# A change to a kernel

A Trainium2 kernel in Tile. Each change is traced through the code before it is run; then its result is given, and at the end why.

## The inputs

From the reference program:

~~~python
D_MODEL = 2048
BATCH = 1
SEQ = 256
DEPTH = 2
DIFF_HEADS = 8
DIFF_HEAD_DIM = 64
DIFF_WIDTH = DIFF_HEADS * 2 * DIFF_HEAD_DIM
PARTIAL_ROPE_DIM = DIFF_HEAD_DIM // 4
MLA_HEADS = 8
MLA_Q_RANK = 512
MLA_KV_RANK = 256
MLA_NOPE_DIM = 128
MLA_ROPE_DIM = 64
MLA_V_DIM = 128
MLA_WIDTH = MLA_HEADS * MLA_V_DIM
IN_SIZES = (DIFF_WIDTH, DIFF_WIDTH, DIFF_WIDTH, MLA_Q_RANK, MLA_KV_RANK, MLA_ROPE_DIM, D_MODEL, D_MODEL)
IN_COLS = 3 * DIFF_WIDTH + MLA_Q_RANK + MLA_KV_RANK + MLA_ROPE_DIM + 2 * D_MODEL
D_FF = -((-8 * D_MODEL) // (3 * 256)) * 256
PLE_DIM = 256
ROPE_THETA = 500000.0
Q_BLOCK = 128
NORM_EPS = 1e-6
SUBLN_EPS = 1e-5
kernel_name = 'hybrid_diffattn_mla_gated_encoder'
_drawn_inputs = setup_inputs
def setup_inputs(seed: int = 0) -> dict:
    key = jax.random.key(seed)
    ks = iter(jax.random.split(key, 32))
    f32 = jnp.float32
    def w(shape, fan_in):
        return jax.random.normal(next(ks), shape, f32) * (fan_in ** -0.5)
    def gain(shape):
        return 1.0 + 0.02 * jax.random.normal(next(ks), shape, f32)
    x = jax.random.normal(next(ks), (BATCH, SEQ, D_MODEL), f32)
    p = jax.random.normal(next(ks), (DEPTH, BATCH, SEQ, PLE_DIM), f32)
    offsets = jax.random.randint(next(ks), (BATCH, 1), 0, SEQ, dtype=jnp.int32)
    positions = jnp.arange(SEQ, dtype=jnp.int32)[None, :] + offsets
    return {
        'x': x,
        'p': p,
        'positions': positions,
        'g_mix': gain((DEPTH, D_MODEL)),
        'w_in': w((DEPTH, D_MODEL, IN_COLS), D_MODEL),
        'lambda_q1': 0.1 * jax.random.normal(next(ks), (DEPTH, DIFF_HEAD_DIM), f32),
        'lambda_k1': 0.1 * jax.random.normal(next(ks), (DEPTH, DIFF_HEAD_DIM), f32),
        'lambda_q2': 0.1 * jax.random.normal(next(ks), (DEPTH, DIFF_HEAD_DIM), f32),
        'lambda_k2': 0.1 * jax.random.normal(next(ks), (DEPTH, DIFF_HEAD_DIM), f32),
        'g_subln': gain((DEPTH, 2 * DIFF_HEAD_DIM)),
        'g_q_latent': gain((DEPTH, MLA_Q_RANK)),
        'w_q_up': w((DEPTH, MLA_Q_RANK, MLA_HEADS * (MLA_NOPE_DIM + MLA_ROPE_DIM)), MLA_Q_RANK),
        'g_kv_latent': gain((DEPTH, MLA_KV_RANK)),
        'w_kv_up': w((DEPTH, MLA_KV_RANK, MLA_HEADS * (MLA_NOPE_DIM + MLA_V_DIM)), MLA_KV_RANK),
        'w_branch_diff': w((DEPTH, DIFF_WIDTH, D_MODEL), DIFF_WIDTH),
        'w_branch_mla': w((DEPTH, MLA_WIDTH, D_MODEL), MLA_WIDTH),
        'w_out': w((DEPTH, D_MODEL, D_MODEL), D_MODEL),
        'g_ffn': gain((DEPTH, D_MODEL)),
        'w_gate_up': w((DEPTH, D_MODEL, 2 * D_FF), D_MODEL),
        'w_down': w((DEPTH, D_FF, D_MODEL), D_FF),
        'w_ple_in': w((DEPTH, PLE_DIM, D_MODEL), PLE_DIM),
        'g_ple': gain((DEPTH, D_MODEL)),
        'w_ple_gate': w((DEPTH, D_MODEL, D_MODEL), D_MODEL),
        'g_final': gain((D_MODEL,)),
    }
def setup_inputs(seed=0):
    import zlib
    import numpy as np
    out = dict(_drawn_inputs(seed))
    spreads = {}
    factors = {'g_mix': 3.196,
     'g_subln': 5.048,
     'g_q_latent': 8.0,
     'g_kv_latent': 8.0,
     'g_ffn': 3.364,
     'g_ple': 153.422,
     'g_final': 23.891}
    for name, (base, spread) in spreads.items():
        noise = np.random.default_rng([zlib.crc32(name.encode()), seed]).standard_normal(out[name].shape)
        drawn = base * np.exp(spread * noise) if base else spread * noise
        out[name] = jnp.asarray(drawn.astype(out[name].dtype))
    for name, factor in factors.items():
        out[name] = (out[name] * factor).astype(out[name].dtype)
    return out
~~~

## The kernel

This version passes the check below.

~~~python
import itertools
import math
from contextlib import ExitStack
import numpy as np
import concourse.bass as bass
import concourse.tile as tile
from concourse import mybir
from concourse._compat import with_exitstack
from concourse.masks import make_identity
F32 = mybir.dt.float32
F32R = mybir.dt.float32r
I32 = mybir.dt.int32
AF = mybir.ActivationFunctionType
ALU = mybir.AluOpType
AX = mybir.AxisListType
P = 128
T = 256
DM = 2048
NC = DM // P
DEPTH = 2
DH = 8
MH = 8
QR = 512
KVR = 256
DFF = 5632
NF = DFF // P
PLE = 256
THETA = 500000.0
EPS = 1e-6
SUB_EPS = 1e-5
MLA_SCALE = (128 + 64) ** -0.5
FF_PARTS = ((0, 14), (14, 28), (28, 44))
PT = 8
W_BUFS = 4
WARM = 8
NO_SYNC = mybir.DependencyInfo(mybir.DependencyClass.NoSync, mybir.DependencyReason.DATA)
TWO_PI = 2.0 * math.pi
C1 = 6.28125
C2 = float(np.float32(math.floor((TWO_PI - C1) * 2.0**20) / 2.0**20))
C3 = float(np.float32(TWO_PI - C1 - C2))
ROUND = 12582912.0
PI_IN = float(np.nextafter(np.float32(math.pi), np.float32(0)))
@with_exitstack
def encoder(ctx, tc, x, p, positions, cols, lams, wq, wk, wv, wcq, wckv, wkr, wga, wgb,
            w_q_up, w_kn, w_v, w_bd, w_bm, w_out, w_gate, w_up, w_down, w_pin, w_pg, rope_c, out):
    nc = tc.nc
    V, A, PE = nc.vector, nc.scalar, nc.tensor
    PSUM = bass.MemoryType.PSUM
    pool = lambda name, bufs=1, **k: ctx.enter_context(tc.tile_pool(name=name, bufs=bufs, **k))
    const = pool("const")
    wts = pool("wts")
    tmp = pool("tmp")
    stat = pool("stat")
    ps_mm = pool("ps_mm", 3, space=PSUM)
    ps_s = pool("ps_s", 3, space=PSUM)
    ps_at = pool("ps_at", 2, space=PSUM)
    def scratch(tag, bufs, n=T):
        return tmp.tile([P, n], F32, tag=tag, name=tag, bufs=bufs)
    def bank(ps=ps_at, tag="at", name="at", shape=(P, 2 * T)):
        return ps.tile(list(shape), F32, tag=tag, name=name)
    def tt(o, a, b, op):
        return V.tensor_tensor(out=o, in0=a, in1=b, op=op)
    def stt(o, a, s, b, op0, op1):
        return V.scalar_tensor_tensor(out=o, in0=a, scalar=s, in1=b, op0=op0, op1=op1)
    def ts(o, a, s1, s2, op0, op1=ALU.bypass):
        return V.tensor_scalar(out=o, in0=a, scalar1=s1, scalar2=s2, op0=op0, op1=op1)
    ua = [const.tile([P, 2 * T], F32R, name=f"ua{j}") for j in range(NC)]
    ub = [const.tile([P, 2 * T], F32R, name=f"ub{j}") for j in range(NC)]
    fb = [const.tile([P, 2, T], F32, name=f"fb{j}") for j in range(8)]
    fc = [const.tile([P, 2, T], F32, name=f"fc{j}") for j in range(2)]
    def fa(j, dt=F32):
        return const.tile([P, 2, T], dt, tag=f"fa{j}", name=f"fa{j}")
    xT = const.tile([P, NC, T], F32, name="xT")
    gcol = const.tile([P, cols.shape[1]], F32, name="gcol")
    rc = const.tile([P, rope_c.shape[1]], F32, name="rc")
    nc.scalar.dma_start(gcol, cols)
    off = {}
    at = 0
    for name, n in COLS:
        off[name] = at
        at += n
    def g(name, i=0):
        return gcol[:, off[name] + i : off[name] + i + 1]
    ident = const.tile([P, P], F32, name="ident")
    make_identity(nc, ident)
    ones = const.tile([P, P], F32, name="ones")
    V.memset(ones, 1.0)
    nc.gpsimd.dma_start(rc, rope_c)
    swap = rc[:, 4 : 4 + P]
    aside = [fa(j) for j in range(5)]
    posi = aside[0][:, 0, :].bitcast(I32)
    posf = aside[0][:, 1, :]
    nc.gpsimd.dma_start(posi, positions.to_broadcast([P, T]))
    def tables():
        V.tensor_copy(posf, posi)
        got = []
        for i, name in enumerate("pm"):
            ang, k, r, a = (aside[j + i][:, m, :] for j in (1, 3) for m in range(2))
            ts(ang, posf, rc[:, 2 * i : 2 * i + 1], None, ALU.mult)
            ts(k, ang, 1.0 / TWO_PI, ROUND, ALU.mult, ALU.add)
            ts(k, k, ROUND, None, ALU.subtract)
            stt(r, k, -C1, ang, ALU.mult, ALU.add)
            stt(r, k, -C2, r, ALU.mult, ALU.add)
            stt(r, k, -C3, r, ALU.mult, ALU.add)
            ts(r, r, PI_IN, -PI_IN, ALU.min, ALU.max)
            stt(a, r, -1.0, r, ALU.mult, ALU.min)
            ts(a, a, math.pi / 2, None, ALU.add)
            cs = const.tile([P, T], F32, name="cos_" + name)
            sn = const.tile([P, T], F32, name="sin_" + name)
            A.activation(cs, a, AF.Sin)
            A.activation(sn, r, AF.Sin)
            ts(sn, sn, rc[:, 2 * i + 1 : 2 * i + 2], None, ALU.mult)
            got += [cs, sn]
        return got
    neg_lam = const.tile([P, DEPTH], F32, name="neg_lam")
    gsub = const.tile([P, DEPTH], F32, name="gsub")
    lam_s = const.tile([P, DEPTH, 2], F32, name="lam_s")
    def lambdas():
        lam_in = fb[1].rearrange("p l (f d) -> p l f d", f=4)
        nc.gpsimd.dma_start(lam_in, lams.to_broadcast([P, DEPTH * 256]).rearrange("p (l f d) -> p l f d", l=DEPTH, f=4))
        for i in range(DEPTH):
            lam_init = 0.8 - 0.6 * math.exp(-0.3 * i)
            pr = fb[2][:, i, :128].rearrange("p (f d) -> p f d", f=2)
            tt(pr, lam_in[:, i, 0:2, :], lam_in[:, i, 2:4, :], ALU.mult)
            V.tensor_reduce(out=lam_s[:, i, :], in_=pr, axis=AX.X, op=ALU.add)
            A.activation(lam_s[:, i, :], lam_s[:, i, :], AF.Exp)
            tt(neg_lam[:, i : i + 1], lam_s[:, i, 1:2], lam_s[:, i, 0:1], ALU.subtract)
            ts(neg_lam[:, i : i + 1], neg_lam[:, i : i + 1], -lam_init, None, ALU.add)
            ts(gsub[:, i : i + 1], g("g_subln", i), 1.0 - lam_init, None, ALU.mult)
    def piece(src, n):
        w = wts.tile([P, PT * P], F32, tag="w32", name="w32", bufs=W_BUFS)
        hi = wts.tile([P, PT * P], F32R, tag="whi", name="whi", bufs=3)
        lo = wts.tile([P, PT * P], F32R, tag="wlo", name="wlo", bufs=3)
        m = n * P
        dst = w[:, :m]
        if len(src.shape) == 3:
            dst = dst.rearrange("p (a b) -> p a b", a=src.shape[1])
        nc.sync.dma_start(dst, src)
        last_split[:] = A.activation(hi[:, :m], w[:, :m], AF.Copy), tt(lo[:, :m], w[:, :m], hi[:, :m].bitcast(F32), ALU.subtract)
        if chores:
            with after_splits():
                chores.pop(0)()
        return hi, lo
    def squared(c):
        for j in range(c // 2, c // 2 + 2):
            A.activation(fb[j], xT[:, 2 * j : 2 * j + 2, :], AF.Square)
            if j:
                tt(fb[0], fb[0], fb[j], ALU.add)
    last_split, last_mm, chores = [], [], []
    def after_splits():
        stack = ExitStack()
        for i in last_split:
            stack.enter_context(tc.issue_after(i.ins))
        return stack
    def product(src, us):
        acc = bank(ps_mm, "mm", "mm")
        n = len(us)
        for a in range(0, n, PT):
            m = min(PT, n - a)
            hi, lo = piece(src[:, a * P : (a + m) * P], m)
            emit(acc, hi, lo, 0, us[a : a + m], a == 0, a + m == n)
        return acc
    def emit(acc, hi, lo, base, us, first, last):
        for j, u in enumerate(us):
            s = slice((base + j) * P, (base + j + 1) * P)
            PE.matmul(acc, hi[:, s], u, start=first and j == 0, stop=False)
            last_mm[:] = [PE.matmul(acc[:, T:], lo[:, s], u[:, :T], start=False, stop=last and j == len(us) - 1)]
    def small(src, us):
        kk = len(us)
        per = PT // kk
        for a in range(0, src.shape[0], per):
            hi, lo = piece(src[a : a + per].rearrange("n p m -> p n m"), PT)
            for j in range(per):
                acc = bank(ps_mm, "mm", "mm")
                emit(acc, hi, lo, j * kk, us, True, True)
                yield a + j, acc
    def joined(acc, o=None):
        t = scratch("join", 3)
        A.activation(t, acc[:, T:], AF.Copy)
        o = scratch("a", 4) if o is None else o
        tt(o, acc[:, :T], t, ALU.add)
        return o
    def split(u, src, gain=None):
        hi, lo = u[:, :T], u[:, T:]
        if gain is None:
            return A.activation(hi, src, AF.Copy), tt(lo, src, hi.bitcast(F32), ALU.subtract)
        return A.activation(hi, src, AF.Copy, scale=gain), stt(lo, src, gain, hi.bitcast(F32), ALU.mult, ALU.subtract)
    def rsqrt(src, n, eps, width):
        v, y, a = (stat.tile([P, 2 * DH], F32, tag="r" + s, name="r" + s, bufs=2)[:, :width] for s in "vya")
        ts(v, src, 1.0 / n, eps, ALU.mult, ALU.add)
        ts(y.bitcast(I32), v.bitcast(I32), -0.5, 1597463007.0, ALU.mult, ALU.add)
        for _ in range(3):
            stt(a, y, -0.5, y, ALU.mult, ALU.mult)
            tt(a, a, v, ALU.mult)
            stt(y, a, 1.5, y, ALU.add, ALU.mult)
        return y
    def square_into(acc, src, first):
        if first:
            A.activation(acc, src, AF.Square)
        else:
            sq = scratch("sq", 2)
            A.activation(sq, src, AF.Square)
            tt(acc, acc, sq, ALU.add)
    def norm(sums, n):
        s = bank()
        for j, a in enumerate(sums):
            for b in range(2):
                PE.matmul(s[:, b : b + 1], a[:, b * P : (b + 1) * P], ones[:, 0:1], start=j + b == 0, stop=j + b == len(sums))
        return rsqrt(s[:, 0:2], n, EPS, 2)
    def spread(col, copied=True):
        dg = stat.tile([P, 2, P], F32, tag="dg", name="dg", bufs=1)
        for b in range(2):
            ts(dg[:, b, :], ident, col[:, b : b + 1], None, ALU.mult)
        s = bank()
        PE.matmul(s[:, :T], ones, dg, start=True, stop=True)
        if not copied:
            return s[:, :T]
        row = stat.tile([P, T], F32, tag="row", name="row", bufs=2)
        A.activation(row, s[:, :T], AF.Copy)
        return row
    def normed(sums, one, two):
        got = [joined(one())]
        col = norm(sums, DM)
        got.append(joined(two()))
        return spread(col), col, got
    def squares():
        return stat.tile([P, T], F32, tag="ssq", name="ssq", bufs=3)
    def stream(us, gain):
        acc = squares()
        def add(c):
            split(us[c], xT[:, c, :], g(gain, c))
            square_into(acc, xT[:, c, :], c == 0)
        return acc, add
    def accumulate(n, acc):
        tt(xT[:, n, :], xT[:, n, :], acc[:, :T], ALU.add)
        tt(xT[:, n, :], xT[:, n, :], acc[:, T:], ALU.add)
    def rotated(a, c_, s_, o):
        r = bank()
        PE.matmul(r[:, :T], swap, a, start=True, stop=True)
        t = scratch("sh", 2)
        tt(t, r[:, :T], s_, ALU.mult)
        tt(o, a, c_, ALU.mult)
        tt(o, o, t, ALU.add)
    def scores(pairs):
        S = bank(ps_s, "S", "S", (P, 2, T))
        for b in range(2):
            for j, (q, k) in enumerate(pairs):
                PE.matmul(S[:, b, :], q[:, b * P : (b + 1) * P], k, start=j == 0, stop=j == len(pairs) - 1)
        return S
    def exps(S, E, scale):
        nm, sm, rs = (stat.tile([P, 2], F32, tag=t, name=t, bufs=4) for t in ("nm", "sm", "rsum"))
        V.tensor_reduce(out=nm, in_=S, axis=AX.X, op=ALU.max, negate=True)
        ts(nm, nm, scale, None, ALU.mult)
        for b in range(2):
            last_exp[0] = A.activation(E[:, b, :], S[:, b, :], AF.Exp, bias=nm[:, b : b + 1], scale=scale, accum_out=sm[:, b : b + 1])
        V.reciprocal(out=rs, in_=sm)
        return rs
    def turned(W, parts=False):
        tp = bank(shape=(P, 2, T))
        for kb in range(2):
            for b in range(2):
                PE.transpose(tp[:, kb, b * P : (b + 1) * P], W[:, b, kb * P : (kb + 1) * P], ident)
        wt = [tmp.tile([P, 2, T], F32R if parts else F32, tag="wt", name="wt", bufs=4) for _ in range(1 + parts)]
        A.activation(wt[0], tp, AF.Copy)
        if not parts:
            return wt[0]
        tt(wt[1], tp, wt[0].bitcast(F32), ALU.subtract)
        return wt
    def head(vals, kb, h):
        return vals[:, kb, h // 4, (h % 4) * P : (h % 4 + 1) * P]
    def weights(tag="E", dt=F32):
        return tmp.tile([P, 2, T], dt, tag=tag, name=tag, bufs=2)
    last_exp = [None]
    ROPE16 = [(j + 8) if j < 8 else (j - 8) if j < 16 else j for j in range(32)]
    def values(src, us, load=None):
        vals = stat.tile([P, 2, 2, 512], F32, tag="vals", name="vals", bufs=1)
        n = len(us)
        for half in range(2):
            banks = [bank(ps_mm, "mm", "mmv") for _ in range(2)]
            small = load and half == 0
            for a, m in ((0, 1), (1, 1), *((a, 2) for a in range(2, n, 2))) if small else ((a, 2) for a in range(0, n, 2)):
                if small:
                    load(a, m)
                hi, lo = piece(src[half][:, a * 512 : (a + m) * 512], 4 * m)
                for j in range(m):
                    s = slice(j * 512, (j + 1) * 512)
                    for b in range(2):
                        xh = us[a + j][:, b * P : (b + 1) * P]
                        xl = us[a + j][:, T + b * P : T + (b + 1) * P]
                        PE.matmul(banks[b], xh, hi[:, s], start=a + j == 0, stop=False)
                        PE.matmul(banks[b], xl, hi[:, s], start=False, stop=False)
                        last_mm[:] = [PE.matmul(banks[b], xh, lo[:, s], start=False, stop=a + j == n - 1)]
                if half or a + m < n:
                    yield
            for b in range(2):
                A.activation(vals[:, b, half, :], banks[b], AF.Copy)
            if not half:
                yield vals
    warm = bank()
    for _ in range(WARM):
        PE.matmul(warm[:, :P], ones, ones, start=True, stop=True)
    def load(c, m):
        tc.keep_in_program_order(nc.sync.dma_start(xT[:, c : c + m, :], x[:, c : c + m, :]))
        for j in range(c, c + m):
            split(ua[j], xT[:, j, :], g("g_mix0", j))
    for L in range(DEPTH):
        steps = values(wv[L], ua, None if L else load)
        for vd in steps:
            if L == 0 and vd is not None:
                chores.extend(lambda c=c: squared(c) for c in range(0, NC, 4))
                for _ in range(4):
                    next(steps)
                with after_splits():
                    rcol = norm([fb[0][:, j, :] for j in range(2)], DM)
                    next(steps)
                    R = spread(rcol)
                    cos_p, sin_p, cos_m, sin_m = tables()
                    lambdas()
                break
            if L:
                next(steps)
                rcol = norm([acc], DM)
                next(steps)
                R = spread(rcol)
                break
        for v in steps:
            vd = vd if v is None else v
        for b in range(2):
            ts(vd[:, b], vd[:, b], rcol[:, b : b + 1], None, ALU.mult)
        cr, sr, crm, srm = (fc[j // 2][:, j % 2, :] for j in range(4))
        for o, t in ((cr, cos_p), (sr, sin_p), (crm, cos_m), (srm, sin_m)):
            tt(o, t, R, ALU.mult)
        qk = [(ub[h], fa(h, F32R).rearrange("p c t -> p (c t)")) for h in range(DH)]
        def queries_keys(h):
            for which, w in enumerate((wq, wk)):
                a = joined(product(w[L, h], ua))
                sh = scratch("sh", 2)
                V.stream_shuffle(sh, a, ROPE16)
                tt(sh, sh, sr, ALU.mult)
                tt(a, a, cr, ALU.mult)
                tt(a, a, sh, ALU.add)
                split(qk[h][which], a)
        cq, ckv = ub[8:12], ub[12:14]
        kr = stat.tile([P, T], F32, tag="kr", name="kr", bufs=1)
        qr = [fc[j // 2][:, j % 2, :] for j in range(4)]
        def latent(us, w, raws):
            ss = squares()
            for c in range(len(us)):
                tt(raws[c], joined(product(w[L, c], ua)), R, ALU.mult)
                square_into(ss, raws[c], c == 0)
            return ss
        def latent_norm(us, gain, raws, col):
            rl = spread(col)
            for c in range(len(us)):
                stt(raws[c], raws[c], g(f"{gain}{L}", c), rl, ALU.mult, ALU.mult)
                split(us[c], raws[c])
        def key_up(n):
            joined(product(w_kn[L, n], ckv), fb[n][:, 1, :])
        def query_up(n):
            acc = product(w_q_up[L, n], cq)
            if n < MH:
                joined(acc, fb[n][:, 0, :])
            else:
                rotated(joined(acc), cos_m, sin_m, qr[n - MH])
        rkv = [fb[7][:, j, :] for j in range(2)]
        rq = [fb[5 + j // 2][:, j % 2, :] for j in range(4)]
        skv = latent(ckv, wckv, rkv)
        sq = latent(cq, wcq, rq)
        col = norm([skv], KVR)
        queries_keys(0)
        latent_norm(ckv, "g_kv_latent", rkv, col)
        col = norm([sq], QR)
        queries_keys(1)
        latent_norm(cq, "g_q_latent", rq, col)
        def beside():
            for h in range(2, DH):
                if h < 6:
                    key_up(2 * h - 4)
                    key_up(2 * h - 3)
                elif h == 6:
                    query_up(0)
                    query_up(1)
                else:
                    rotated(joined(product(wkr[L, 0], ua)), crm, srm, kr)
                yield
                queries_keys(h)
                yield
            for some in ((8, 2, 3), (9, 4), (10, 5), (11, 6, 7)):
                for n in some:
                    query_up(n)
                yield
        def gate(w, store, n):
            tt(store(n), joined(product(w[L, n], ua)), R, ALU.mult)
        def gate_a(n):
            if n % 2 == 0:
                gas.append(fa(n // 2))
            return gas[n // 2][:, n % 2, :]
        def gate_b(n):
            return fb[n // 2][:, n % 2, :]
        gas = []
        def sigmoid(sg):
            si = A.activation(sg, sg, AF.Sigmoid)
            tc.add_manual_dep(si.ins, last_exp[0].ins.name, NO_SYNC, reason="one change of tables")
        fill = beside()
        od = []
        ssd = stat.tile([P, 2 * DH], F32, tag="ssd", name="ssd", bufs=1)
        def diff_weights(h):
            q, k = qk[h]
            E, r = [weights(), weights("E1")], []
            for c in range(2):
                d = slice(c * 64, (c + 1) * 64)
                qh, ql, kh, kl = q[d, :T], q[d, T:], k[d, :T], k[d, T:]
                r.append(exps(scores([(qh, kh), (qh, kl), (ql, kh)]), E[c], 0.125))
            ts(r[1], r[1], neg_lam[:, L : L + 1], None, ALU.mult)
            for b in range(2):
                ts(E[0][:, b, :], E[0][:, b, :], r[0][:, b : b + 1], None, ALU.mult)
                stt(E[0][:, b, :], E[1][:, b, :], r[1][:, b : b + 1], E[0][:, b, :], ALU.mult, ALU.add)
            return E[0]
        def diff_out(h, W):
            wt = turned(W)
            yield
            o = bank()
            for b in range(2):
                for kb in range(2):
                    PE.matmul(o[:, b * P : (b + 1) * P], wt[:, kb, b * P : (b + 1) * P], head(vd, kb, h), start=kb == 0, stop=kb == 1)
            f = fa(h)
            od.append(f[:, 0, :])
            A.activation(od[h], o[:, :T], AF.Copy)
            for b in range(2):
                A.activation(f[:, 1, :P], od[h][:, b * P : (b + 1) * P], AF.Square, accum_out=ssd[:, 2 * h + b : 2 * h + b + 1])
        def pipelined(weigh, put, heads, step):
            W = weigh(0)
            for h in range(heads):
                step()
                nxt = weigh(h + 1) if h + 1 < heads else None
                out = put(h, W)
                next(out)
                step()
                next(out, None)
                W = nxt
        pipelined(diff_weights, diff_out, DH, lambda: next(fill, None))
        for _ in fill:
            pass
        rd = rsqrt(ssd, P, SUB_EPS, 2 * DH)
        ods = ub[:8]
        for h in range(DH):
            t = bank()
            for b in range(2):
                o = od[h][:, b * P : (b + 1) * P]
                ts(o, o, rd[:, 2 * h + b : 2 * h + b + 1], None, ALU.mult)
                PE.transpose(t[:, b * P : (b + 1) * P], o, ident)
            split(ods[h], t[:, :T], gsub[:, L : L + 1])
        vm, = (v for v in values(w_v[L], ckv) if v is not None)
        oms = ub[8:]
        todo = iter(range(NC))
        def mla_weights(h):
            d = slice((h % 2) * 64, (h % 2) * 64 + 64)
            E = weights()
            r = exps(scores([(fb[h][:, 0, :], fb[h][:, 1, :]), (qr[h // 2][d], kr[d])]), E, MLA_SCALE)
            for b in range(2):
                ts(E[:, b, :], E[:, b, :], r[:, b : b + 1], None, ALU.mult)
            return E
        def mla_out(h, W):
            v = head(vm, slice(None), h)
            vs = weights("E1", F32R)
            vh, vl = vs[:, :, :P], vs[:, :, P:]
            A.activation(vh, v, AF.Copy)
            tt(vl, v, vh.bitcast(F32), ALU.subtract)
            wh, wl = turned(W, True)
            yield
            o = bank()
            for kb in range(2):
                for j, (a, b) in enumerate(((vh, wh), (vh, wl), (vl, wh))):
                    PE.matmul(o[:, :T], a[:, kb, :], b[:, kb, :], start=kb + j == 0, stop=kb + j == 3)
            split(oms[h], o[:, :T])
        pipelined(mla_weights, mla_out, MH, lambda: gate(wga, gate_a, next(todo)))
        for n in range(NC):
            gate(wgb, gate_b, n)
        ms = ua
        for n in range(NC):
            ga, gb = gas[n // 2][:, n % 2, :], gate_b(n)
            sigmoid(ga)
            sigmoid(gb)
            yd = joined(product(w_bd[L, n], ods))
            tt(yd, yd, ga, ALU.mult)
            ym = joined(product(w_bm[L, n], oms))
            tt(ym, ym, gb, ALU.mult)
            tt(yd, yd, ym, ALU.add)
            split(ms[n], yd)
        acc, add = stream(ub, f"g_ffn{L}")
        for n in range(NC):
            accumulate(n, product(w_out[L, n], ms))
            add(n)
        R, _, pre = normed([acc], lambda: product(w_gate[L, 0], ub), lambda: product(w_up[L, 0], ub))
        pT, es = ua[14:], []
        raw = fb[0]
        nc.scalar.dma_start(raw, p[L])
        for c in range(2):
            split(pT[c], raw[:, c, :])
        for part, (f0, f1) in enumerate(FF_PARTS):
            for f in range(f0, f1):
                a = pre.pop(0) if pre else joined(product(w_gate[L, f], ub))
                tt(a, a, R, ALU.mult)
                s = scratch("sig", 2)
                A.activation(s, a, AF.Sigmoid)
                tt(a, a, s, ALU.mult)
                tt(a, a, R, ALU.mult)
                b = pre.pop(0) if pre else joined(product(w_up[L, f], ub))
                tt(b, b, a, ALU.mult)
                split(ua[f - f0], b)
            last = part == len(FF_PARTS) - 1
            if last:
                acc, add = stream(ub, f"g_ple{L}")
            for n in range(NC):
                accumulate(n, product(w_down[L, n][:, f0 * P : f1 * P], ua[: f1 - f0]))
                if part == 1:
                    if n % 2 == 0:
                        es.append(fa(n // 2))
                    joined(product(w_pin[L, n], pT), es[n // 2][:, n % 2, :])
                if last:
                    add(n)
        R, _, pre = normed([acc], lambda: product(w_pg[L, 0], ub), lambda: product(w_pg[L, 1], ub))
        final = L == DEPTH - 1
        if final:
            sums = [squares(), squares()]
            def add(n):
                square_into(sums[n // (NC - 1)], xT[:, n, :], n % (NC - 1) == 0)
                A.activation(xT[:, n, :], xT[:, n, :], AF.Copy, scale=g("g_final", n))
        else:
            acc, add = stream(ua, f"g_mix{L + 1}")
        for n in range(NC):
            a = pre.pop(0) if pre else joined(product(w_pg[L, n], ub))
            tt(a, a, R, ALU.mult)
            s = scratch("sig", 2)
            A.activation(s, a, AF.Sigmoid)
            tt(s, s, es[n // 2][:, n % 2, :], ALU.mult)
            tt(xT[:, n, :], xT[:, n, :], s, ALU.add)
            add(n)
    R = spread(norm(sums, DM), copied=False)
    for n, m in ((0, 1), (1, 1), (2, 2), (4, 4), (8, 4), (12, 4)):
        o = xT[:, n : n + m, :]
        tt(o, o, R[:, None, :].to_broadcast([P, m, T]), ALU.mult)
        nc.sync.dma_start(out[:, n : n + m, :], o)
COLS = [("g_mix0", 16), ("g_mix1", 16), ("g_ffn0", 16), ("g_ffn1", 16), ("g_ple0", 16), ("g_ple1", 16), ("g_final", 16),
        ("g_q_latent0", 4), ("g_q_latent1", 4), ("g_kv_latent0", 2), ("g_kv_latent1", 2), ("g_subln", 2)]
def rope_constants():
    c = np.zeros((P, 4 + P), np.float32)
    f32 = np.float32
    for base, dim in ((0, 16), (2, 64)):
        inv = f32(THETA) ** (-np.arange(0, dim, 2, dtype=f32) / f32(dim))
        for q in range(P):
            d = q % 64
            if d < dim:
                c[q, base] = inv[d % (dim // 2)]
                c[q, base + 1] = -1.0 if d < dim // 2 else 1.0
    for q in range(P):
        c[q, 4 + (q ^ 32)] = 1.0
    return c
def tiles(w):
    d, k, n = w.shape
    w = w.reshape(d, k // P, P, n // P, P).transpose(0, 3, 2, 1, 4)
    return np.ascontiguousarray(w).reshape(d, n // P, P, k)
def wide(w):
    d, k, n = w.shape
    w = w.reshape(d, k // P, P, n // 512, 512).transpose(0, 3, 2, 1, 4)
    return np.ascontiguousarray(w).reshape(d, n // 512, P, k // P * 512)
def columns(v):
    return v.reshape(-1, P).T
def laid_out(a):
    a = {k: np.asarray(v) for k, v in a.items()}
    w_in = a["w_in"]
    cut = np.cumsum([0, 1024, 1024, 1024, QR, KVR, 64, DM, DM])
    z = [w_in[:, :, cut[j] : cut[j + 1]] for j in range(8)]
    up = a["w_q_up"].reshape(DEPTH, QR, MH, 192)
    kv = a["w_kv_up"].reshape(DEPTH, KVR, MH, 256)
    flat = lambda w: w.reshape(w.shape[0], w.shape[1], -1)
    named = {f"{n}{i}": a[n][i] for n in ("g_mix", "g_ffn", "g_ple", "g_q_latent", "g_kv_latent") for i in range(DEPTH)}
    named["g_final"] = a["g_final"]
    named["g_subln"] = a["g_subln"]
    return {
        "x": np.ascontiguousarray(a["x"][0].T.reshape(NC, P, T).transpose(1, 0, 2)),
        "p": np.ascontiguousarray(a["p"][:, 0].transpose(0, 2, 1).reshape(DEPTH, 2, P, T).transpose(0, 2, 1, 3)),
        "positions": np.ascontiguousarray(a["positions"]),
        "cols": np.ascontiguousarray(np.concatenate([columns(named[n]) for n, _ in COLS], axis=1)),
        "lams": np.ascontiguousarray(np.stack([a["lambda_q1"], a["lambda_q2"], a["lambda_k1"], a["lambda_k2"]], axis=1).reshape(1, -1)),
        "wq": tiles(z[0]), "wk": tiles(z[1]), "wv": wide(z[2]), "wcq": tiles(z[3]), "wckv": tiles(z[4]),
        "wkr": tiles(np.concatenate([z[5], z[5]], axis=2)), "wga": tiles(z[6]), "wgb": tiles(z[7]),
        "w_q_up": tiles(np.concatenate([flat(up[..., :128]), flat(up[..., 128:])], axis=2)),
        "w_kn": tiles(flat(kv[..., :128])), "w_v": wide(flat(kv[..., 128:])),
        "w_bd": tiles(a["w_branch_diff"]), "w_bm": tiles(a["w_branch_mla"]), "w_out": tiles(a["w_out"]),
        "w_gate": tiles(a["w_gate_up"][:, :, :DFF]), "w_up": tiles(a["w_gate_up"][:, :, DFF:]),
        "w_down": tiles(a["w_down"]), "w_pin": tiles(a["w_ple_in"]), "w_pg": tiles(a["w_ple_gate"]),
        "rope_c": rope_constants(),
    }
def kernel(**inputs):
    import concourse.bacc as bacc
    from concourse.bass_utils import run_bass_kernel_spmd
    nc = bacc.Bacc("TRN2", target_bir_lowering=False, num_devices=1)
    arrays, args = {}, []
    for name, a in laid_out(inputs).items():
        arrays[f"in_{name}"] = a
        args.append(nc.dram_tensor(f"in_{name}", a.shape, mybir.dt.from_np(a.dtype), kind="ExternalInput").ap())
    args.append(nc.dram_tensor("out_y", (P, NC, T), F32, kind="ExternalOutput").ap())
    with tile.TileContext(nc, schedule_with_timeline_sim=True) as tc:
        encoder(tc, *args)
    r = run_bass_kernel_spmd(nc, [arrays], core_ids=[0])
    y = r.results[0]["out_y"]
    return np.ascontiguousarray(y.transpose(2, 1, 0)).reshape(1, T, DM)
~~~

## The check

Each version is built for the chip and then run in the instruction-level simulator with its race detector on. The run must end, and the outputs must be finite and agree with the reference within bounds. A version can fail by a data race, a semaphore race, a deadlock, NaN or inf, wrong values, a read of memory that it has not written, or a refusal by the build. The simulator fills memory that was never written with NaN and refuses most reads of bytes that still belong to an earlier tile. Tile gives a tile its slot at its first write; tiles of one tag take their slots in the order in which the code first writes them, while other ready work may be reordered; a deadlock over slots is found when the kernel is built.

## Change 1, to the kernel above

~~~diff
--- before.py
+++ after.py
@@ -66,10 +66,11 @@
         return V.tensor_scalar(out=o, in0=a, scalar1=s1, scalar2=s2, op0=op0, op1=op1)
     ua = [const.tile([P, 2 * T], F32R, name=f"ua{j}") for j in range(NC)]
     ub = [const.tile([P, 2 * T], F32R, name=f"ub{j}") for j in range(NC)]
-    fb = [const.tile([P, 2, T], F32, name=f"fb{j}") for j in range(8)]
-    fc = [const.tile([P, 2, T], F32, name=f"fc{j}") for j in range(2)]
-    def fa(j, dt=F32):
-        return const.tile([P, 2, T], dt, tag=f"fa{j}", name=f"fa{j}")
+    def slot(name):
+        return lambda j, dt=F32: const.tile([P, 2, T], dt, tag=f"{name}{j}", name=f"{name}{j}")
+    fa, fb, fc = slot("fa"), slot("fb"), slot("fc")
+    def operand(t):
+        return t.rearrange("p c t -> p (c t)")
     xT = const.tile([P, NC, T], F32, name="xT")
     gcol = const.tile([P, cols.shape[1]], F32, name="gcol")
     rc = const.tile([P, rope_c.shape[1]], F32, name="rc")
@@ -116,11 +117,12 @@
     gsub = const.tile([P, DEPTH], F32, name="gsub")
     lam_s = const.tile([P, DEPTH, 2], F32, name="lam_s")
     def lambdas():
-        lam_in = fb[1].rearrange("p l (f d) -> p l f d", f=4)
+        lam_in = fb(1).rearrange("p l (f d) -> p l f d", f=4)
         nc.gpsimd.dma_start(lam_in, lams.to_broadcast([P, DEPTH * 256]).rearrange("p (l f d) -> p l f d", l=DEPTH, f=4))
+        prs = fb(2)
         for i in range(DEPTH):
             lam_init = 0.8 - 0.6 * math.exp(-0.3 * i)
-            pr = fb[2][:, i, :128].rearrange("p (f d) -> p f d", f=2)
+            pr = prs[:, i, :128].rearrange("p (f d) -> p f d", f=2)
             tt(pr, lam_in[:, i, 0:2, :], lam_in[:, i, 2:4, :], ALU.mult)
             V.tensor_reduce(out=lam_s[:, i, :], in_=pr, axis=AX.X, op=ALU.add)
             A.activation(lam_s[:, i, :], lam_s[:, i, :], AF.Exp)
@@ -143,10 +145,11 @@
         return hi, lo
     def squared(c):
         for j in range(c // 2, c // 2 + 2):
-            A.activation(fb[j], xT[:, 2 * j : 2 * j + 2, :], AF.Square)
+            sq0.append(fb(j))
+            A.activation(sq0[j], xT[:, 2 * j : 2 * j + 2, :], AF.Square)
             if j:
-                tt(fb[0], fb[0], fb[j], ALU.add)
-    last_split, last_mm, chores = [], [], []
+                tt(sq0[0], sq0[0], sq0[j], ALU.add)
+    last_split, last_mm, chores, sq0 = [], [], [], []
     def after_splits():
         stack = ExitStack()
         for i in last_split:
@@ -224,7 +227,7 @@
         got.append(joined(two()))
         return spread(col), col, got
     def squares():
-        return stat.tile([P, T], F32, tag="ssq", name="ssq", bufs=3)
+        return stat.tile([P, T], F32, tag="ssq", name="ssq", bufs=2)
     def stream(us, gain):
         acc = squares()
         def add(c):
@@ -239,8 +242,11 @@
         PE.matmul(r[:, :T], swap, a, start=True, stop=True)
         t = scratch("sh", 2)
         tt(t, r[:, :T], s_, ALU.mult)
-        tt(o, a, c_, ALU.mult)
-        tt(o, o, t, ALU.add)
+        tt(a, a, c_, ALU.mult)
+        tt(a, a, t, ALU.add)
+        split(o, a)
+    def three(q, k):
+        return [(q[:, :T], k[:, :T]), (q[:, :T], k[:, T:]), (q[:, T:], k[:, :T])]
     def scores(pairs):
         S = bank(ps_s, "S", "S", (P, 2, T))
         for b in range(2):
@@ -311,7 +317,7 @@
                 for _ in range(4):
                     next(steps)
                 with after_splits():
-                    rcol = norm([fb[0][:, j, :] for j in range(2)], DM)
+                    rcol = norm([sq0[0][:, j, :] for j in range(2)], DM)
                     next(steps)
                     R = spread(rcol)
                     cos_p, sin_p, cos_m, sin_m = tables()
@@ -327,10 +333,10 @@
             vd = vd if v is None else v
         for b in range(2):
             ts(vd[:, b], vd[:, b], rcol[:, b : b + 1], None, ALU.mult)
-        cr, sr, crm, srm = (fc[j // 2][:, j % 2, :] for j in range(4))
+        cr, sr, crm, srm = (t[:, j, :] for t in (fc(0), fc(1)) for j in range(2))
         for o, t in ((cr, cos_p), (sr, sin_p), (crm, cos_m), (srm, sin_m)):
             tt(o, t, R, ALU.mult)
-        qk = [(ub[h], fa(h, F32R).rearrange("p c t -> p (c t)")) for h in range(DH)]
+        qk = [(ub[h], operand(fa(h, F32R))) for h in range(DH)]
         def queries_keys(h):
             for which, w in enumerate((wq, wk)):
                 a = joined(product(w[L, h], ua))
@@ -341,8 +347,8 @@
                 tt(a, a, sh, ALU.add)
                 split(qk[h][which], a)
         cq, ckv = ub[8:12], ub[12:14]
-        kr = stat.tile([P, T], F32, tag="kr", name="kr", bufs=1)
-        qr = [fc[j // 2][:, j % 2, :] for j in range(4)]
+        kr = stat.tile([P, 2 * T], F32R, tag="kr", name="kr", bufs=1)
+        qn, kn, qr = [], [], ub[14:]
         def latent(us, w, raws):
             ss = squares()
             for c in range(len(us)):
@@ -355,15 +361,19 @@
                 stt(raws[c], raws[c], g(f"{gain}{L}", c), rl, ALU.mult, ALU.mult)
                 split(us[c], raws[c])
         def key_up(n):
-            joined(product(w_kn[L, n], ckv), fb[n][:, 1, :])
+            kn.append(operand(fb(n, F32R)))
+            split(kn[n], joined(product(w_kn[L, n], ckv)))
         def query_up(n):
-            acc = product(w_q_up[L, n], cq)
+            a = joined(product(w_q_up[L, n], cq))
             if n < MH:
-                joined(acc, fb[n][:, 0, :])
+                qn.append(operand(fa(n, F32R)))
+                split(qn[n], a)
             else:
-                rotated(joined(acc), cos_m, sin_m, qr[n - MH])
-        rkv = [fb[7][:, j, :] for j in range(2)]
-        rq = [fb[5 + j // 2][:, j % 2, :] for j in range(4)]
+                if n > MH + 1:
+                    qr.append(operand(fc(n - MH - 2, F32R)))
+                rotated(a, cos_m, sin_m, qr[n - MH])
+        raws = [fb(j)[:, m, :] for j in (5, 6, 7) for m in range(2)]
+        rq, rkv = raws[:4], raws[4:]
         skv = latent(ckv, wckv, rkv)
         sq = latent(cq, wcq, rq)
         col = norm([skv], KVR)
@@ -377,18 +387,19 @@
                 if h < 6:
                     key_up(2 * h - 4)
                     key_up(2 * h - 3)
-                elif h == 6:
-                    query_up(0)
-                    query_up(1)
-                else:
+                elif h == 7:
                     rotated(joined(product(wkr[L, 0], ua)), crm, srm, kr)
                 yield
                 queries_keys(h)
                 yield
-            for some in ((8, 2, 3), (9, 4), (10, 5), (11, 6, 7)):
+            settle(0)
+            for some in ((8, 0), (9, 1), (10, 2), (11, 3)):
                 for n in some:
                     query_up(n)
                 yield
+            settle(4)
+            for n in range(4, MH):
+                query_up(n)
         def gate(w, store, n):
             tt(store(n), joined(product(w[L, n], ua)), R, ALU.mult)
         def gate_a(n):
@@ -396,21 +407,22 @@
                 gas.append(fa(n // 2))
             return gas[n // 2][:, n % 2, :]
         def gate_b(n):
-            return fb[n // 2][:, n % 2, :]
-        gas = []
+            if n % 2 == 0:
+                gbs.append(fb(n // 2))
+            return gbs[n // 2][:, n % 2, :]
+        gas, gbs = [], []
         def sigmoid(sg):
             si = A.activation(sg, sg, AF.Sigmoid)
             tc.add_manual_dep(si.ins, last_exp[0].ins.name, NO_SYNC, reason="one change of tables")
         fill = beside()
-        od = []
+        od, ods = [], ub[:8]
         ssd = stat.tile([P, 2 * DH], F32, tag="ssd", name="ssd", bufs=1)
         def diff_weights(h):
             q, k = qk[h]
             E, r = [weights(), weights("E1")], []
             for c in range(2):
                 d = slice(c * 64, (c + 1) * 64)
-                qh, ql, kh, kl = q[d, :T], q[d, T:], k[d, :T], k[d, T:]
-                r.append(exps(scores([(qh, kh), (qh, kl), (ql, kh)]), E[c], 0.125))
+                r.append(exps(scores(three(q[d], k[d])), E[c], 0.125))
             ts(r[1], r[1], neg_lam[:, L : L + 1], None, ALU.mult)
             for b in range(2):
                 ts(E[0][:, b, :], E[0][:, b, :], r[0][:, b : b + 1], None, ALU.mult)
@@ -428,6 +440,15 @@
             A.activation(od[h], o[:, :T], AF.Copy)
             for b in range(2):
                 A.activation(f[:, 1, :P], od[h][:, b * P : (b + 1) * P], AF.Square, accum_out=ssd[:, 2 * h + b : 2 * h + b + 1])
+        def settle(h0):
+            rd = rsqrt(ssd[:, 2 * h0 : 2 * h0 + 8], P, SUB_EPS, 8)
+            for h in range(h0, h0 + 4):
+                t = bank()
+                for b in range(2):
+                    o, j = od[h][:, b * P : (b + 1) * P], 2 * (h - h0) + b
+                    ts(o, o, rd[:, j : j + 1], None, ALU.mult)
+                    PE.transpose(t[:, b * P : (b + 1) * P], o, ident)
+                split(ods[h], t[:, :T], gsub[:, L : L + 1])
         def pipelined(weigh, put, heads, step):
             W = weigh(0)
             for h in range(heads):
@@ -441,22 +462,13 @@
         pipelined(diff_weights, diff_out, DH, lambda: next(fill, None))
         for _ in fill:
             pass
-        rd = rsqrt(ssd, P, SUB_EPS, 2 * DH)
-        ods = ub[:8]
-        for h in range(DH):
-            t = bank()
-            for b in range(2):
-                o = od[h][:, b * P : (b + 1) * P]
-                ts(o, o, rd[:, 2 * h + b : 2 * h + b + 1], None, ALU.mult)
-                PE.transpose(t[:, b * P : (b + 1) * P], o, ident)
-            split(ods[h], t[:, :T], gsub[:, L : L + 1])
         vm, = (v for v in values(w_v[L], ckv) if v is not None)
         oms = ub[8:]
         todo = iter(range(NC))
         def mla_weights(h):
             d = slice((h % 2) * 64, (h % 2) * 64 + 64)
             E = weights()
-            r = exps(scores([(fb[h][:, 0, :], fb[h][:, 1, :]), (qr[h // 2][d], kr[d])]), E, MLA_SCALE)
+            r = exps(scores(three(qn[h], kn[h]) + three(qr[h // 2][d], kr[d])), E, MLA_SCALE)
             for b in range(2):
                 ts(E[:, b, :], E[:, b, :], r[:, b : b + 1], None, ALU.mult)
             return E
@@ -478,7 +490,7 @@
             gate(wgb, gate_b, n)
         ms = ua
         for n in range(NC):
-            ga, gb = gas[n // 2][:, n % 2, :], gate_b(n)
+            ga, gb = (t[n // 2][:, n % 2, :] for t in (gas, gbs))
             sigmoid(ga)
             sigmoid(gb)
             yd = joined(product(w_bd[L, n], ods))
@@ -493,7 +505,7 @@
             add(n)
         R, _, pre = normed([acc], lambda: product(w_gate[L, 0], ub), lambda: product(w_up[L, 0], ub))
         pT, es = ua[14:], []
-        raw = fb[0]
+        raw = fb(0)
         nc.scalar.dma_start(raw, p[L])
         for c in range(2):
             split(pT[c], raw[:, c, :])
~~~

### Trace

1. The diff in order.
 - Lines 66-76: `fb` and `fc` stop being lists of fixed tiles. `slot(name)` returns a lambda that makes a new tile per call, under tag `fb{j}`/`fc{j}`, in pool `const` (one slot per tag). `operand` flattens to `[P, 512]`.
 - `lambdas`: `fb(1)`, and `prs = fb(2)` taken before the loop.
 - `squared`: tiles kept in `sq0`; `norm` reads `sq0[0]`.
 - `squares()`: tag `ssq` from 3 slots to 2.
 - `rotated` computes in place in `a`, then splits into `o`; `three` builds hi/lo pairs.
 - `cr, sr, crm, srm` from `fc(0), fc(1)`; `kr` becomes `[P, 2*T]` F32R; `qn`, `kn` lists; `qr = ub[14:]` extended from `fc`.
 - `key_up`, `query_up`: split outputs in `fb(n)`, `fa(n)`.
 - `raws` is built by a comprehension over `fb(j)` for 5, 6, 7; `rq` is the first four, `rkv` the last two.
 - `beside`, `settle`: normalising and transposing of `od` in two halves, `ods = ub[:8]`.
 - `gate_b`, `gbs`; `scores(three(...) + three(...))`; `raw = fb(0)`.

2. Does space grow? `kr` goes from 1024 to 2048 bytes a partition and `ssq` loses one slot of 1024 bytes. The tags `fb0..7` and `fc0..1` hold the same 2048 bytes as the former tiles. The net is 0, so no space question arises.

3. `squared`: four chores, c = 0, 4, 8, 12, give j = 0,1 then 2,3, 4,5, 6,7, so `sq0[j]` is the tile appended at that moment. Four `next(steps)` calls run one piece each, and each piece pops one chore, so all eight exist before `norm`. In `lambdas`, `fb(1)` and `fb(2)` follow the last reads of `sq0[1]` and `sq0[2]`. The `prs` tile is made once for both i. This closes.

4. `ssq` with 2 slots: could three be live? In layer 1 the carried `acc` is last read in `norm([acc], DM)`, inside the values loop, before `skv` and `sq` are made. At the end `sums` needs two, and the earlier `acc` was read in `normed`. Two suffice.

5. `cr, sr, crm, srm = (t[:, j, :] for t in (fc(0), fc(1)) for j in range(2))`: the tuple is built once, so there is one tile per tag and two halves of each. Replacement in `fc(0)` happens at `query_up(10)`; the last reader of `cr` and `sr` is `queries_keys(7)`, on the 12th resume of `fill`. `query_up(10)` runs on the 15th. `fc(1)` is replaced on the 16th, after `kr` was rotated on the 11th. Closed by that count.

6. `settle(0)` runs on the 13th resume, the first step of head 6. By then `diff_out` for heads 0 to 5 has finished, so `od[0..3]` and `ssd` columns 0..7 are written. It overwrites `ub[0..3]`, whose queries were read by `diff_weights(0..3)`. `query_up(0)` then takes `fa(0)` after `od[0]` was read. `settle(4)` runs in `for _ in fill`, after `od[7]`. In `qn`, the append order 0,1,2,3, then 4..7 matches the indices. This closes.

7. `qr[0]`, `qr[1]` are `ub[14]`, `ub[15]`, which are also `oms[6]`, `oms[7]`. They are read by `mla_weights(0..3)` and written by `mla_out(6)` and `mla_out(7)`, later in the code, so the tracked order holds. `gate_a(2h)` takes `fa(h)` on the first step of head h, after `weigh(h)` read `qn[h]`. `gate_b` follows all reads of `kn`. Operands of `three` are F32R on both sides. These hold.

8. Now `raws = [fb(j)[:, m, :] for j in (5, 6, 7) for m in range(2)]`. How often is `fb(j)` called? It stands in the element expression, so it runs for every pair (j, m): six calls, against three names. Unlike the line of step 5, nothing holds one tile for both halves. So `raws[0]` is half 0 of one `fb5` tile and `raws[1]` is half 1 of a second `fb5` tile; likewise for `fb6` and `fb7`. `rkv = raws[4:]` is half 0 of tile X and half 1 of tile Y, both of tag `fb7`, which has one slot.

9. Does the second tile get its slot in time? `skv = latent(ckv, wckv, rkv)`:
 - c = 0: `tt(raws[0], joined(product(w[L, 0], ua)), R, ALU.mult)` is the first write of X. `square_into` reads X into `ss`.
 - c = 1: `tt(raws[1], ...)` is the first write of Y. It needs the slot of `fb7`, which X holds until all X's accessors are done.

 X's remaining accessors are in `latent_norm(ckv, "g_kv_latent", rkv, col)`: `stt(raws[0], raws[0], ..., rl, ...)` and the `split(us[0], raws[0])`.

10. Could those accessors run before Y is written? They need `rl = spread(col)`, and `col = norm([skv], KVR)`. `skv` includes the square of `rkv[1]`, that is of Y, by `square_into(ss, raws[1], False)`. So Y's write waits for X's release, X's release waits for `latent_norm`, and `latent_norm` waits for `col`, which waits for Y. The cycle is closed by data dependencies alone, so no reordering of ready work removes it. The same shape holds for `rq`: `raws[0]` and `raws[1]` share `fb5`, with `sq` summing over all four before `latent_norm` reads `raws[0]`.

11. Might a stale read or overwritten data appear instead? In code order X is made and written before Y, and X's later reads are recorded as accessors of X, so its release comes after them. Y is therefore never placed over live X bytes; the allocator has no slot to give. The disjoint halves do not help, since the slot is given per tile, not per half.

12. Weighing: steps 2 to 7 found their accesses ordered. The finding of steps 8 to 10 is met in layer 0, right after the value projection, on every schedule. A refusal over operands or space has no support in the printed lines. The forecast is a deadlock over the slot of `fb7`, found when the kernel is built.

Verdict before the run: it deadlocks (chance of passing: 3 in 100).

### Result

The version deadlocked.

~~~text
DeadlockException: Deadlock detected!
Tile fb7_597 (needed by I-699, InstTensorTensor from kernel.py::62) is waiting for a slot of tag 'fb7' (without tag= or offset=, a tile's tag is its name) of pool 'const' (bufs=1); all of that tag's slots are held by fb7_596.
Tile fb5_593 (needed by I-804, InstTensorTensor from kernel.py::62) is waiting for a slot of tag 'fb5' (without tag= or offset=, a tile's tag is its name) of pool 'const' (bufs=1); all of that tag's slots are held by fb5_592.
Tile fb6_595 (needed by I-910, InstTensorTensor from kernel.py::62) is waiting for a slot of tag 'fb6' (without tag= or offset=, a tile's tag is its name) of pool 'const' (bufs=1); all of that tag's slots are held by fb6_594.
Tile whi_1346 (needed by I-1349, InstActivation from kernel.py::141) is waiting for a slot of tag 'whi' (without tag= or offset=, a tile's tag is its name) of pool 'wts' (bufs=3); all of that tag's slots are held by whi_1245, whi_1263, whi_1324.
Tile w32_1463 (needed by I-1466, InstDMACopy from kernel.py::140) is waiting for a slot of tag 'w32' (without tag= or offset=, a tile's tag is its name) of pool 'wts' (bufs=4); all of that tag's slots are held by w32_1345, w32_1379, w32_1401, w32_1445.
If the tiles on a line above must be live at the same time, raise bufs= for their tag or give some of them another tag.
  line 616, in kernel: with tile.TileContext(nc, schedule_with_timeline_sim=True) as tc:
~~~

## Trying a fix

Steps 8 to 10 found this fault. The held fb7_596, fb5_592 and fb6_594 are each pair's half-0 tiles; the waiting fb7_597, fb5_593 and fb6_595 are the half-1 tiles. The repair must call `fb(j)` once per name.

~~~diff
--- before.py
+++ after.py
@@ -373,5 +373,5 @@
                     qr.append(operand(fc(n - MH - 2, F32R)))
                 rotated(a, cos_m, sin_m, qr[n - MH])
-        raws = [fb(j)[:, m, :] for j in (5, 6, 7) for m in range(2)]
+        raws = [t[:, m, :] for t in (fb(5), fb(6), fb(7)) for m in range(2)]
         rq, rkv = raws[:4], raws[4:]
         skv = latent(ckv, wckv, rkv)
~~~

Each pair of halves now shares one tile, so `rkv[1]` and `rq[1]` are written into slots already held, and the sums can finish. Three calls replace six and space is unchanged. `key_up(5)` to `key_up(7)` take these tags only after both `latent_norm` calls. The other renewed tags, recounted through `settle`, `query_up` and the gates, have their last reads earlier in the code. The remaining risk is a later fault in the F32R operands that the build never reached. Chance of passing: 90 in 100.

The patched version passed the check.

The pass confirms that one tile per tag for both halves cures the deadlock, and that no second fault stood behind it in the simulator; the patched version was not run on a chip. The patch adds no order and gives up no part of the change: the renewed tags, the split operands, `settle` and the two `ssq` slots all stay. Building `rq` and `rkv` from tiles held in names would serve equally, but no run tested that.

## Why change 1 failed

The rule is in the kernel's `tile` calls and in the message: a tag of pool `const` has one slot, and a tile keeps it until its last accessor. Two tiles of one tag must therefore not be needed at the same time. Before the change `fb` was a list of fixed tiles, so indexing it twice gave the same tile and both halves shared one slot.

The `whi` and `w32` lines are likely the backlog of weight pieces behind these; the message does not link them.

On a chip. The build stops while the instructions are being ordered, so no program exists and nothing reaches a chip.

The trace in hindsight. The forecast was right. Steps 8 to 10 decided it: six calls against three names, then the cycle through `col`. The message confirms them for all three tags that step 8 names, `fb5`, `fb6` and `fb7`. The patched version, in which only the `raws` line differs, passed, so the `ssq` pair, the `fc` replacement, `settle` and the `ub[14:]` reuse raise no fault in the simulator.

To carry over. Where a list of fixed tiles becomes a function that makes a new tile on each call, count the calls in every comprehension, above all where the call stands in the element expression, against the slots of its tag. Then check whether the earlier tile's last reader must wait, directly or through other tiles, for the later tile's first write.
